# A change to a kernel

A Trainium2 kernel in Tile for eight cores. Each change is traced through the code before it is run; then its result is given, and at the end why.

## The inputs

From the reference program:

~~~python
D_MODEL = 1024
BATCH = 1
SEQ = 512
DEPTH = 1
DEC_BATCH = 1
DEC_SEQ = 512
PAST_LEN = 128
HEAD_DIM = 64
MIX_WIDTH = D_MODEL
A_WIDTH = MIX_WIDTH // 2
B_WIDTH = MIX_WIDTH - A_WIDTH
A_HEADS = A_WIDTH // HEAD_DIM
A_KV_HEADS = A_HEADS // 4
A_GROUP = A_HEADS // A_KV_HEADS
B_HEADS = B_WIDTH // HEAD_DIM
Q_BLOCK = 128
GRID_W = 64
WIN_ROWS = 8
WIN_COLS = 16
ROPE_THETA = 10000.0
ROPE_AXIS_DIM = HEAD_DIM // 2
D_FF = 4 * D_MODEL
EPS = 1e-6
IN_COLS = A_WIDTH + 2 * A_KV_HEADS * HEAD_DIM + 3 * B_WIDTH
kernel_name = "hybrid_gqa_axialrope_natten_encoder"
_drawn_inputs = setup_float32
def setup_float32(seed: int = 0) -> dict:
    key = jax.random.key(0)
    ks = jax.random.split(key, 16)
    f32 = jnp.float32
    def gain(k, shape):
        return (1.0 + 0.02 * jax.random.normal(k, shape)).astype(f32)
    def weight(k, shape, fan_in):
        return (jax.random.normal(k, shape) * fan_in ** -0.5).astype(f32)
    return {
        "x_prompt": jax.random.normal(ks[0], (BATCH, SEQ, D_MODEL), f32),
        "x_sample": jax.random.normal(ks[1], (DEC_BATCH, DEC_SEQ, D_MODEL), f32),
        "norm_attn_g": gain(ks[2], (DEPTH, D_MODEL)),
        "w_in": weight(ks[3], (DEPTH, D_MODEL, IN_COLS), D_MODEL),
        "q_norm_g": gain(ks[4], (DEPTH, HEAD_DIM)),
        "k_norm_g": gain(ks[5], (DEPTH, HEAD_DIM)),
        "nat_rel_bias": (0.1 * jax.random.normal(ks[6], (DEPTH, B_HEADS, 2 * WIN_ROWS - 1, 2 * WIN_COLS - 1))).astype(f32),
        "out_norm_a_g": gain(ks[7], (DEPTH, A_WIDTH)),
        "out_norm_b_g": gain(ks[8], (DEPTH, B_WIDTH)),
        "w_out": weight(ks[9], (DEPTH, MIX_WIDTH, D_MODEL), MIX_WIDTH),
        "norm_mlp_g": gain(ks[10], (DEPTH, D_MODEL)),
        "w_up": weight(ks[11], (DEPTH, D_MODEL, D_FF), D_MODEL),
        "w_down": weight(ks[12], (DEPTH, D_FF, D_MODEL), D_FF),
        "final_norm_g": gain(ks[13], (D_MODEL,)),
    }
def setup_float32(seed=0):
    import zlib
    import numpy as np
    out = dict(_drawn_inputs(seed))
    spreads = {}
    factors = {'q_norm_g': 5.538,
     'k_norm_g': 4.674,
     'out_norm_a_g': 5.317,
     'out_norm_b_g': 5.513,
     'norm_mlp_g': 3.856,
     'final_norm_g': 2.729}
    for name, (base, spread) in spreads.items():
        noise = np.random.default_rng([zlib.crc32(name.encode()), seed]).standard_normal(out[name].shape)
        drawn = base * np.exp(spread * noise) if base else spread * noise
        out[name] = __import__('jax').numpy.asarray(drawn.astype(out[name].dtype))
    for name, factor in factors.items():
        out[name] = (out[name] * factor).astype(out[name].dtype)
    return out
def setup_inputs():
    return {k: jnp.asarray(v).astype(jnp.bfloat16) for k, v in setup_float32(0).items()}
~~~

## The kernel

This version passes the check below.

~~~python
from contextlib import ExitStack
import numpy as np
import concourse.bass as bass
from concourse import mybir
BF = mybir.dt.bfloat16
FH = mybir.dt.float16
F32 = mybir.dt.float32
ACTF = mybir.ActivationFunctionType
OP = mybir.AluOpType
AX = mybir.AxisListType
EPS = 1e-6
BIG = 1e30
GROUPS = [list(range(8))]
def input_shard_spec():
    eight = ("core_a", "core_b", "hbm")
    return {
        "nat_rel_bias": (None, eight, None, None),
        "w_up": (None, None, eight),
        "w_down": (None, eight, None),
    }
def _tables():
    p = np.arange(128)
    pos = np.zeros((128, 4, 2))
    for j in range(4):
        n = j * 128 + p
        pos[:, j, 0] = (n % 64) // 8
        pos[:, j, 1] = (n // 64) * 8 + n % 8
    fr = 10000.0 ** (-np.arange(16, dtype=np.float32) / 16)
    ang = pos[:, :, :, None] * fr
    cos = np.concatenate([np.cos(ang)] * 2, axis=2).reshape(128, 4, 64)
    sin = np.concatenate([-np.sin(ang), np.sin(ang)], axis=2).reshape(128, 4, 64)
    ident = np.eye(128)
    rev = ident[::-1]
    same = (p[:, None] // 4 == p[None, :] // 4) / 1024
    q = 127 - p
    qc = (q // 64) * 8 + q % 8
    delta = np.arange(32)[None, :] - qc[:, None] - 8
    ok = (delta >= -8) & (delta <= 7)
    mask = np.where(ok, 0.0, -1.0)[:, None, :].repeat(8, axis=1).reshape(128, 256)
    a = np.concatenate([ident, cos.reshape(128, 256), sin.reshape(128, 256), mask, rev, same], axis=1)
    return np.ascontiguousarray(a.astype(np.float16))
def kernel(tc, ins, outs):
    nc = tc.nc
    T, V, S, G, SP = nc.tensor, nc.vector, nc.scalar, nc.gpsimd, nc.sync
    consts = nc.inline_tensor(_tables(), name="consts")
    relpad = nc.dram_tensor("relpad", [1, 512], BF)
    relexp = nc.dram_tensor("relexp", [16, 15, 32], BF)
    zeros = nc.inline_tensor(np.zeros((1, 64), np.uint16), name="zeros")[:, :].bitcast(BF)
    with (tc.sbuf_pool(name="sb", bufs=1) as sb, tc.sbuf_pool(name="wk", bufs=2) as wk,
          tc.psum_pool(name="ps", bufs=4) as psp):
        def ps(shape, dt=F32, tag="mm"):
            return psp.tile(shape, dt, tag=tag, name="ps_" + tag)
        def t(shape, dt, name):
            return sb.tile(shape, dt, name=name)
        hT = [t([128, 8, 8, 64], BF, f"hT{s}") for s in range(2)]
        rsT = t([8, 2, 128], F32, "rsT")
        xgT = [t([128, 8, 8, 64], BF, f"xgT{s}") for s in range(2)]
        Y = [t([128, 2, 4, 64], BF, f"Y{s}") for s in range(2)]
        pieces = (((0, 2), (2, 2)), ((0, 2), (2, 1), (3, 1)))
        mo = [[t([64 * n, 8, 256], BF, f"mo{s}{b}") for b, n in pieces[s]] for s in range(2)]
        go = [[t([64 * n, 8, 256], BF, f"go{s}{b}") for b, n in pieces[s]] for s in range(2)]
        cst = t([128, 256 * 3 + 128 * 3], FH, "cst")
        gin_b = t([128, 8], BF, "gin_b")
        graw = t([128, 2, 64], BF, "graw")
        x = t([128, 1024], BF, "x")
        w = t([128, 8, 3, 2, 64], BF, "w")
        trev = t([128, 8, 32], BF, "trev")
        wo = t([128, 8, 1024], BF, "wo")
        wu = t([128, 8, 512], BF, "wu")
        wd = t([128, 4, 1024], BF, "wd")
        go_b = t([128, 8], BF, "go_b")
        gm_b = t([128, 8], BF, "gm_b")
        gf = t([128, 256], BF, "gf")
        win = ins["w_in"][0].rearrange("(p kb) c -> p kb c", kb=8)
        SP.dma_start(out=cst[:], in_=consts[:, :])
        G.dma_start(out=graw[:, 0], in_=bass.AP(ins["q_norm_g"], 0, [[0, 128], [1, 64]]))
        G.dma_start(out=graw[:, 1], in_=bass.AP(ins["k_norm_g"], 0, [[0, 128], [1, 64]]))
        G.dma_start(out=gin_b[:], in_=ins["norm_attn_g"].rearrange("o (p kb) -> p (o kb)", kb=8))
        pid = nc.partition_id()
        for s, nm in ((0, "x_prompt"), (1, "x_sample")):
            src = ins[nm].rearrange("o (r c) f -> (o r) c f", r=8)[:, bass.ds(pid * 8, 8), :]
            (S if s else SP).dma_start(out=x[s * 64:(s + 1) * 64, :], in_=src)
        S.preload_act_table_set("natural_log_exp_and_others")
        def load_w(cols):
            for m, b, lo, width in cols:
                idx = pid // 4 if width == 128 else pid
                SP.dma_start(out=w[:, :, m, b, :], in_=win[:, :, lo:lo + width][:, :, bass.ds(idx * 64, 64)])
        load_w(((0, 0, 0, 512), (1, 0, 512, 128), (0, 1, 768, 512), (1, 1, 1280, 512)))
        G.dma_start(out=relpad[:, 0:8], in_=zeros[:, 0:8])
        G.dma_start(out=relpad[:, 473:512], in_=zeros[:, 0:39])
        G.dma_start(out=relpad[:, 8:473], in_=ins["nat_rel_bias"].rearrange("o h a b -> (o h) (a b)"))
        def late_loads(after):
            for tile, src in ((wo[:, 0:4, :], ins["w_out"][0, 0:512, :].rearrange("(r dh) o -> r dh o", dh=4)),
                              (wo[:, 4:8, :], ins["w_out"][0, 512:1024, :].rearrange("(r dh) o -> r dh o", dh=4)),
                              (wu[:], ins["w_up"][0].rearrange("(kb p) c -> p kb c", p=128)),
                              (wd[:], ins["w_down"][0].rearrange("(kb p) c -> p kb c", p=128))):
                G.tensor_copy(out=tile[0:1, 0, 0:1], in_=after)
                SP.dma_start(out=tile, in_=src)
            for m, nm in ((0, "out_norm_a_g"), (1, "out_norm_b_g")):
                G.dma_start(out=go_b[:, m * 4:m * 4 + 4], in_=ins[nm].rearrange("o (r dh) -> r (o dh)", dh=4))
            G.dma_start(out=gm_b[:], in_=ins["norm_mlp_g"].rearrange("o (kb p) -> p (o kb)", p=128), allow_slow_non_contiguous=True)
            G.dma_start(out=gf[:], in_=bass.AP(ins["final_norm_g"], 0, [[0, 32], [256, 4], [1, 256]]))
        gqk = t([128, 2, 2, 2, 16], BF, "gqk")
        def const_tile(val, name):
            c = t([128, 1], F32, name)
            V.memset(c[:], val)
            return c
        eps = const_tile(EPS, "eps")
        zero = const_tile(0.0, "zero")
        ones = t([128, 128], BF, "ones")
        V.memset(ones[:], 1.0 / 512)
        warm = t([128, 512], BF, "warm")
        V.memset(warm[:], 0.0)
        identb = t([128, 128], BF, "identb")
        identh = cst[:, 0:128]
        identf = t([128, 128], F32, "identf")
        cosc = cst[:, 128:384].rearrange("p (j d) -> p j d", j=4)
        sinc = cst[:, 384:640].rearrange("p (j d) -> p j d", j=4)
        revb = t([128, 128], BF, "revb")
        same = t([128, 128], F32, "same")
        mask = t([128, 256], F32, "mask")
        tabC = t([128, 4, 2, 64], FH, "tabC")
        tabS = t([128, 4, 2, 64], FH, "tabS")
        kz = [[t([128, 512], FH, f"kz{m}{s}") for s in range(2)] for m in range(2)]
        bias_e = t([128, 2, 2, 8, 8], BF, "bias_e")
        def rstd(out, ss, scale=1.0):
            S.activation(out, ss, ACTF.Ln, bias=eps[0:ss.shape[0]], scale=scale)
            S.activation(out, out, ACTF.Exp, bias=zero[0:ss.shape[0]], scale=-0.5)
        cc_ctx = tc.collective(replica_groups=GROUPS, sems=26,
                               shared_outs=[a[:] for a in hT + [rsT] + xgT + Y + mo[0] + mo[1] + go[0] + go[1]])
        with cc_ctx as cc:
            sems = iter(cc.sems)
            def send(out, in_, **kw):
                sem = next(sems)
                inc = cc.remote_dma_broadcast_einops(out, in_, remote_sem=sem, **kw)
                cc.wait_inc(sem, inc, acquire=[out])
            junk = t([128, 1024], BF, "junk")
            ss0 = t([128, 1], F32, "ss0")
            rs0 = t([128, 1], F32, "rs0")
            rsmine = t([1, 2, 2, 64], F32, "rsmine")
            hmine = t([128, 8, 2, 64], BF, "hmine")
            wf = t([128, 8, 3, 2, 64], FH, "wf")
            bias_s = t([128, 8, 32], BF, "bias_s")
            ginq = t([128, 8], BF, "ginq")
            E = mybir.EngineType
            order = ExitStack()
            order.enter_context(tc.manual_schedule(engines={E.PE, E.DVE, E.Activation, E.SP, E.Pool}))
            if True:
                V.tensor_copy(out=identb[:], in_=identh)
                V.tensor_copy(out=identf[:], in_=identh)
                def warmup(n):
                    wps = ps([128, 512])
                    for _ in range(n):
                        T.matmul(wps[:], lhsT=warm[:, 0:128], rhs=warm[:], start=True, stop=True)
                def fold(cols):
                    for m, b in cols:
                        src = w[:, :, m, b, :]
                        g_ = ginq if (m, b) == (0, 1) else gin_b
                        if m < 2 and b == 0:
                            for h in range(2):
                                V.tensor_tensor(out=wf[:, :, m, 0, h * 32:h * 32 + 32].rearrange("p k (a f) -> p k a f", a=2),
                                                in0=src.rearrange("p k (a h f) -> p k h a f", a=2, h=2)[:, :, h],
                                                in1=g_[:].unsqueeze(2).unsqueeze(3).to_broadcast([128, 8, 2, 16]), op=OP.mult)
                        else:
                            (G if m == 2 else V).tensor_tensor(out=wf[:, :, m, b, :], in0=src, in1=g_[:].unsqueeze(2).to_broadcast([128, 8, 64]), op=OP.mult)
                V.tensor_scalar(ginq[:], gin_b[:], 0.125, None, OP.mult)
                warmup(8)
                tps = ps([128, 8, 128], BF, "ax")
                for kb in range(8):
                    T.transpose(tps[:, kb, :], x[:, kb::8], identb[:])
                for kh in range(2):
                    o_ = hmine[:, kh * 4:kh * 4 + 4].rearrange("p k s t -> p (k s t)")
                    i_ = tps[:, kh * 4:kh * 4 + 4, :].rearrange("p k t -> p (k t)")
                    if kh:
                        S.copy(o_, i_)
                    else:
                        V.tensor_copy(out=o_, in_=i_)
                S.activation(junk[:], x[:], ACTF.Square, accum_out=ss0[:])
                for kh in range(2):
                    send(hT[0][:, kh * 4:kh * 4 + 4], hmine[:, kh * 4:kh * 4 + 4, 0, :], repeat="R p k t -> S p k R t")
                rstd(rs0[:], ss0[:], 1.0 / 1024)
                fold(((0, 0), (1, 0), (0, 1), (1, 1)))
                warmup(6)
                rps = ps([1, 128], F32, "ax")
                T.matmul(rps[:], lhsT=rs0[:], rhs=identf[:], start=True, stop=True)
                V.tensor_copy(out=rsmine[:], in_=rps[:].rearrange("p (s t) -> p s t", s=2).unsqueeze(2).to_broadcast([1, 2, 2, 64]))
                V.tensor_copy(out=w[0:1, 0, 2, :, 0:1], in_=rsmine[:, :, 0, 0:1])
                load_w(((2, 0, 640, 128), (2, 1, 1792, 512)))
                send(rsT[:], rsmine[:].rearrange("p s d t -> p s (d t)"), repeat="R p s t -> S (R p) s t")
                for kh in range(2):
                    send(hT[1][:, kh * 4:kh * 4 + 4], hmine[:, kh * 4:kh * 4 + 4, 1, :], repeat="R p k t -> S p k R t")
                G.dma_start(out=relexp[:, :, :], in_=bass.AP(relpad, 0, [[1, 16], [31, 15], [1, 32]]))
                for m in range(2):
                    for s in range(2):
                        G.memset(kz[m][s][(1 - m) * 64:(2 - m) * 64, :], 0.0)
                G.memset(bias_e[:], -BIG)
                for m in range(2):
                    V.tensor_scalar(gqk[:, m], graw[:, m].rearrange("p (a h f) -> p h a f", a=2, h=2), 1.0 if m else 0.125, None, OP.mult)
                    gg = gqk[:, m].rearrange("p h a f -> p (h a f)")
                    V.tensor_tensor(out=tabC[:, :, m, :], in0=cosc,
                                    in1=gg.unsqueeze(1).to_broadcast([128, 4, 64]), op=OP.mult)
                    for h in range(2):
                        V.tensor_tensor(out=tabS[:, :, m, h * 32:h * 32 + 32],
                                        in0=sinc[:, :, h * 32:h * 32 + 32],
                                        in1=gg[:, 32 - h * 32:64 - h * 32].unsqueeze(1).to_broadcast([128, 4, 32]), op=OP.mult)
                V.tensor_copy(out=revb[:], in_=cst[:, 896:1024])
                V.tensor_copy(out=same[:], in_=cst[:, 1024:1152])
                V.tensor_scalar(mask[:], cst[:, 640:896], BIG, None, OP.mult)
            for i2 in range(2):
                SP.dma_start(out=trev[i2 * 64:(i2 + 1) * 64], in_=bass.AP(relexp, 8 * 480 * i2, [[32, 8], [480, 8], [1, 256]]))
            late_loads(hT[0][0:1, 4, 0, 0:1])
            yt = [[t([128, 4, 64], BF, f"yt{s}{a}") for a in range(2)] for s in range(2)]
            yT = [[t([64, 512], BF, f"yT{s}{a}") for a in range(2)] for s in range(2)]
            qk = [t([128, 4, 2, 2, 64], FH, f"qk{s}") for s in range(2)]
            vv = [t([128, 4, 2, 66], BF, f"vv{s}") for s in range(2)]
            for s in range(2):
                G.memset(vv[s][:, :, :, 64:66], 1.0)
            qT = [t([128, 512], FH, f"qT{s}") for s in range(2)]
            qTe = [t([128, 2, 64], FH, f"qTe{s}") for s in range(2)]
            rsc = t([128, 2, 4], F32, "rsc")
            def run(g, n=100):
                for _ in range(n):
                    if next(g, 1) == 1:
                        return False
                return True
            pj = {}
            def part(s, j, lo, hi, c0, c1):
                if (s, j) not in pj:
                    pj[s, j] = ps([128, 512])
                for kb in range(lo, hi):
                    T.matmul(pj[s, j][:, c0:c1], lhsT=hT[s][:, kb, 2 * j:2 * j + 2, :].rearrange("p R t -> p (R t)"),
                             rhs=wf[:, kb].rearrange("p a b d -> p (a b d)")[:, c0:c1], start=kb == 0, stop=kb == 7)
            def evac_qk(s, j):
                S.activation(qk[s][:, j].rearrange("p a b d -> p (a b d)"), pj[s, j][:, 0:256], ACTF.Copy, scale=rsc[:, s, j:j + 1])
            def project0():
                for j in range(4):
                    part(0, j, 0, 4, 0, 256)
                rp = ps([128, 2, 8], F32, "ax")
                for s in range(2):
                    T.matmul(rp[:, s, :], lhsT=rsT[:, s, :], rhs=identf[0:8, 0:8], start=True, stop=True)
                for o in range(2):
                    V.tensor_copy(out=rsc[o * 64:o * 64 + 64], in_=rp[o * 64:o * 64 + 64, :, o::2])
                for j in range(4):
                    part(0, j, 4, 8, 0, 256)
                    evac_qk(0, j)
                yield
            def project1():
                for j in range(4):
                    part(1, j, 0, 4, 0, 256)
                    if j == 3:
                        yield
                    part(1, j, 4, 8, 0, 256)
                    yield
                    evac_qk(1, j)
                    yield
            def project_v(s):
                p = ps([128, 4, 2, 64])
                for j in range(4):
                    for kb in range(8):
                        T.matmul(p[:, j].rearrange("p a d -> p (a d)"), lhsT=hT[s][:, kb, 2 * j:2 * j + 2, :].rearrange("p R t -> p (R t)"),
                                 rhs=wf[:, kb, 2].rearrange("p b d -> p (b d)"), start=kb == 0, stop=kb == 7)
                    yield
                if s:
                    V.tensor_tensor(out=vv[s][:, :, :, 0:64], in0=p[:], in1=rsc[:, s].unsqueeze(2).unsqueeze(3).to_broadcast([128, 4, 2, 64]), op=OP.mult)
                else:
                    for j in range(4):
                        S.activation(vv[s][:, j, :, 0:64], p[:, j], ACTF.Copy, scale=rsc[:, s, j:j + 1])
                yield
            def rope(s):
                e = G if s else V
                h = []
                for jp in range(2):
                    js = slice(2 * jp, 2 * jp + 2)
                    xa = qk[s][:, js, :, 0, :]
                    sq = wk.tile([128, 2, 2, 64], BF, name="sq")
                    t1 = wk.tile([128, 2, 2, 64], FH, name="t1")
                    t2 = wk.tile([128, 2, 2, 64], FH, name="t2")
                    rr = wk.tile([128, 2, 2], F32, name="rr")
                    h.append((xa, sq, t1, t2, rr))
                    e.tensor_tensor(out=sq[:], in0=xa, in1=xa, op=OP.mult)
                    if not s:
                        V.tensor_reduce(out=rr[:], in_=sq[:], axis=AX.X, op=OP.add)
                        rstd(rr[:], rr[:], 1.0 / 64)
                    e.tensor_tensor(out=t1[:], in0=xa, in1=tabC[:, js], op=OP.mult)
                    for hf in range(2):
                        (G if jp else e).tensor_tensor(out=t2[:, :, :, hf * 32:hf * 32 + 32], in0=xa[:, :, :, 32 - hf * 32:64 - hf * 32],
                                        in1=tabS[:, js, :, hf * 32:hf * 32 + 32], op=OP.mult)
                    if s:
                        yield
                for xa, sq, t1, t2, rr in h:
                    if s:
                        V.tensor_reduce(out=rr[:], in_=sq[:], axis=AX.X, op=OP.add)
                        rstd(rr[:], rr[:], 1.0 / 64)
                    e.tensor_tensor(out=t1[:], in0=t1[:], in1=t2[:], op=OP.add)
                    if s:
                        yield
                    e.tensor_tensor(out=xa, in0=t1[:], in1=rr[:].unsqueeze(3).to_broadcast([128, 2, 2, 64]), op=OP.mult)
                yield
                pq = ps([128, 4, 128], FH, "ax")
                pk = ps([128, 4, 128], FH, "ax")
                for jj in ((0, 1), (2, 3)):
                    c_ = slice(jj[0] * 128, jj[0] * 128 + 256)
                    for j in jj:
                        T.transpose(pk[:, j, :], qk[s][:, j, 1].rearrange("p b d -> p (b d)"), identh)
                    for j in jj:
                        T.transpose(pq[:, j, :], qk[s][:, j, 0].rearrange("p b d -> p (b d)"), identh)
                    if s == 0:
                        S.copy(kz[0][s][0:64, c_], pk[0:64].rearrange("p j t -> p (j t)")[:, c_])
                        V.tensor_copy(out=qT[s][:, c_], in_=pq[:].rearrange("p j t -> p (j t)")[:, c_])
                        yield
                if s:
                    S.copy(kz[0][s][0:64, :], pk[0:64].rearrange("p j t -> p (j t)"))
                    yield
                    V.tensor_copy(out=qT[s][:], in_=pq[:].rearrange("p j t -> p (j t)"))
                    yield
                S.copy(kz[1][s][64:128, :], pk[64:128].rearrange("p j t -> p (j t)"))
                V.tensor_copy(out=qTe[s][:], in_=pq[:].rearrange("p j (b t) -> p (j b) t", b=2)[:, ::7, :])
                yield
            def bias_tables():
                G.tensor_tensor(out=bias_s[:].rearrange("p a b -> p (a b)"), in0=trev[:].rearrange("p a b -> p (a b)"),
                                in1=mask[:], op=OP.add)
                for lo in range(2):
                    half = 1 - lo
                    for blk in range(2):
                        G.tensor_copy(out=bias_e[half * 64:half * 64 + 64, lo, blk], in_=trev[half * 64:half * 64 + 64, :, 8 + blk * 8:16 + blk * 8])
            class Unit:
                def __init__(u, s, a, i):
                    u.s, u.a, u.i = s, a, i
                def scores(u):
                    s, i = u.s, u.i
                    p = u.p = ps([128, 2, 256])
                    if u.a:
                        T.matmul(p[:].rearrange("p a k -> p (a k)"), lhsT=qT[s][:, i * 128:(i + 1) * 128], rhs=kz[0][s][:], start=True, stop=True)
                        return
                    for jj in range(2):
                        j = i * 2 + jj
                        if j < 3:
                            brhs = bias_s[:].rearrange("p r (b c) -> p b r c", c=8)
                            q_ = qT[s][:, 64 + 128 * j:192 + 128 * j]
                            k_ = kz[1][s][:, 128 * j:128 * j + 256]
                        else:
                            brhs = bias_e[:].rearrange("p l b r c -> p (l b r c)")
                            q_ = qTe[s][:].rearrange("p a b -> p (a b)")
                            k_ = kz[1][s][:].rearrange("p (a b) -> p a b", b=128)[:, ::3, :]
                        T.matmul(p[:, jj, :], lhsT=revb[:], rhs=brhs, start=True, stop=False)
                        T.matmul(p[:, jj, :], lhsT=q_, rhs=k_, start=False, stop=True)
                def softmax(u):
                    p = u.p
                    u.P = wk.tile([128, 512], FH, name="P", tag="P", bufs=4)
                    nm = wk.tile([128, 2], F32, name="nm", tag="nm", bufs=4)
                    if u.a:
                        V.tensor_reduce(out=nm[:, 0:1], in_=p[:].rearrange("p a k -> p (a k)"), axis=AX.X, op=OP.max, negate=True)
                        S.activation(u.P[:], p[:].rearrange("p a k -> p (a k)"), ACTF.Exp, bias=nm[:, 0:1])
                        return
                    V.tensor_reduce(out=nm[:], in_=p[:], axis=AX.X, op=OP.max, negate=True)
                    for jj in range(2):
                        S.activation(u.P[:, jj * 256:jj * 256 + 256], p[:, jj, :], ACTF.Exp, bias=nm[:, jj:jj + 1])
                def transpose(u, act):
                    pt = ps([128, 4, 128], FH, "ax")
                    for k in range(4):
                        T.transpose(pt[:, k, :], u.P[:, k * 128:(k + 1) * 128], identh)
                    u.PT = wk.tile([128, 4, 128], FH, name="PT", tag="PT", bufs=3)
                    if act:
                        S.copy(u.PT[:], pt[:])
                    else:
                        V.tensor_copy(out=u.PT[:], in_=pt[:])
                def values(u):
                    s, i, PT = u.s, u.i, u.PT
                    y = ps([128, 2, 66], F32, "ax")
                    rc = wk.tile([128, 2], F32, name="rc", tag="rc", bufs=4)
                    if u.a:
                        for kt in range(4):
                            T.matmul(y[:, 0, 0:65], lhsT=PT[:, kt, :], rhs=vv[s][:, kt, 0, 0:65], start=kt == 0, stop=kt == 3)
                        V.reciprocal(rc[:, 0:1], y[:, 0, 64:65])
                        V.tensor_scalar(yt[s][0][:, i, :], y[:, 0, 0:64], rc[:, 0:1], None, OP.mult)
                        return
                    for jj in range(2):
                        j = i * 2 + jj
                        kts = (j, j + 1) if j < 3 else (0, 3)
                        for k in range(2):
                            T.matmul(y[:, jj, 0:65], lhsT=PT[:, jj * 2 + k, :], rhs=vv[s][:, kts[k], 1, 0:65], start=k == 0, stop=k == 1)
                    V.reciprocal(rc[:], y[:, :, 64])
                    V.tensor_tensor(out=yt[s][1][:, 2 * i:2 * i + 2, :], in0=y[:, :, 0:64],
                                    in1=rc[:].unsqueeze(2).to_broadcast([128, 2, 64]), op=OP.mult)
            def ship(s, m):
                yp = ps([64, 512], BF, "ax")
                for i in range(4):
                    if m == 0:
                        o_ = yp[:, i * 128:(i + 1) * 128]
                    elif i < 3:
                        o_ = yp[:, 64 + 128 * i:192 + 128 * i]
                    else:
                        o_ = yp[:].rearrange("p (a b) -> p a b", b=64)[:, ::7, :]
                    T.transpose(o_, yt[s][m][:, i, :], identb[:])
                S.copy(yT[s][m][:], yp[:])
                send(Y[s][:, m], yT[s][m][:].rearrange("p (S t) -> p S t", S=8),
                     rearrange="R (dl dh) S t -> S (R dl) dh t", sizes=dict(dh=4))
            def units(s):
                return [Unit(s, True, i) for i in range(4)] + [Unit(s, False, i) for i in range(2)]
            x1mine = [t([128, 8, 64], BF, f"x1mine{s}") for s in range(2)]
            x1r = [[t([64 * n, 256], BF, f"x1r{s}{b}") for b, n in pieces[s]] for s in range(2)]
            r2 = [t([128, len(pieces[s])], F32, f"r2{s}") for s in range(2)]
            acc = [t([128, len(pieces[s])], F32, f"acc{s}") for s in range(2)]
            for s in range(2):
                G.memset(acc[s][:], 0.0)
            def wout(s):
                sq = wk.tile([128, 2, 4, 64], BF, name="sqy", bufs=1)
                Yn = wk.tile([128, 2, 4, 64], BF, name="Yn")
                for m in range(2):
                    V.tensor_tensor(out=sq[:, m], in0=Y[s][:, m], in1=Y[s][:, m], op=OP.mult)
                    G.tensor_tensor(out=Yn[:, m], in0=Y[s][:, m], in1=go_b[:, m * 4:m * 4 + 4].unsqueeze(2).to_broadcast([128, 4, 64]), op=OP.mult)
                    yield
                p = ps([128, 2, 64], F32, "ax")
                for m in range(2):
                    for dh in range(4):
                        T.matmul(p[:, m, :], lhsT=ones[:], rhs=sq[:, m, dh, :], start=dh == 0, stop=dh == 3)
                rb = wk.tile([128, 2, 64], F32, name="rb")
                rstd(rb[:], p[:])
                yield
                for m in range(2):
                    V.tensor_tensor(out=Yn[:, m], in0=Yn[:, m], in1=rb[:, m].unsqueeze(1).to_broadcast([128, 4, 64]), op=OP.mult)
                yield
                xg = wk.tile([128, 8, 64], BF, name="xg")
                for oh in range(2):
                    p = ps([128, 4, 64])
                    for o4 in range(4):
                        ob = oh * 4 + o4
                        T.matmul(p[:, o4, :], lhsT=x[:, ob * 128:(ob + 1) * 128], rhs=identb[:, s * 64:s * 64 + 64], start=True, stop=False)
                        for k in range(8):
                            T.matmul(p[:, o4, :], lhsT=wo[:, k, ob * 128:(ob + 1) * 128], rhs=Yn[:, k // 4, k % 4, :], start=False, stop=k == 7)
                    sl = slice(oh * 4, oh * 4 + 4)
                    V.tensor_tensor(out=xg[:, sl], in0=p[:], in1=gm_b[:, sl].unsqueeze(2).to_broadcast([128, 4, 64]), op=OP.mult)
                    S.copy(x1mine[s][:, sl], p[:])
                    send(xgT[s][:, sl], xg[:, sl, :], repeat="R p k t -> S p k R t")
                    yield
            def row_sums(a):
                n = a.shape[0]
                p = ps([n, a.shape[1]], F32, "ax")
                T.matmul(p[:], lhsT=same[0:n, 0:n], rhs=a, start=True, stop=True)
                return p
            def residual(s):
                p = ps([64, 8, 128], BF, "ax")
                for kb in range(8):
                    T.transpose(p[:, kb, :], x1mine[s][:, kb, :], identb[:])
                x1n = wk.tile([64, 1024], BF, name="x1n", bufs=1)
                S.copy(x1n[:], p[:].rearrange("p k f -> p (k f)"))
                for i, (b, n) in enumerate(pieces[s]):
                    SP.dma_start(out=x1r[s][i][:], in_=x1n[b * 16:(b + n) * 16, :])
                yield
                for i, (b, n) in enumerate(pieces[s]):
                    S.activation(junk[0:64 * n, 0:256], x1r[s][i][:], ACTF.Square, accum_out=acc[s][0:64 * n, i:i + 1])
                yield
                p = row_sums(acc[s][:])
                V.tensor_scalar(r2[s][:], p[:], EPS, None, OP.add)
                V.reciprocal(r2[s][:], r2[s][:])
                yield
            uT = [t([128, 4, 4, 8, 16], BF, f"uT{s}") for s in range(2)]
            def up(s):
                for f in range(4):
                    p = ps([128, 512])
                    for kb in range(8):
                        T.matmul(p[:], lhsT=wu[:, kb, f * 128:(f + 1) * 128], rhs=xgT[s][:, kb].rearrange("p R t -> p (R t)"), start=kb == 0, stop=kb == 7)
                    r = wk.tile([128, 512], F32, name="relu", tag="relu", bufs=2)
                    S.activation(r[:], p[:], ACTF.Relu)
                    if s == 0:
                        yield
                    rv = r[:].rearrange("p (R b t) -> p R b t", R=8, b=4)
                    V.tensor_tensor(out=uT[s][:, f].rearrange("p b R t -> p R b t"), in0=rv, in1=rv, op=OP.mult)
                    yield
            def down(s):
                for b in range(4):
                    dn = wk.tile([128, 4, 256], BF, name="dn", bufs=3)
                    for q in range(2):
                        p = ps([128, 512])
                        for f in range(4):
                            T.matmul(p[:], lhsT=uT[s][:, f, b].rearrange("p R t -> p (R t)"),
                                     rhs=wd[:, f, q * 512:(q + 1) * 512], start=f == 0, stop=f == 3)
                        o_ = dn[:, q * 2:q * 2 + 2, :].rearrange("p a n -> p (a n)")
                        if q or (s == 1 and b >= 2):
                            S.copy(o_, p[:])
                        else:
                            V.tensor_copy(out=o_, in_=p[:])
                    i = [k for k, (lo, n) in enumerate(pieces[s]) if lo <= b][-1]
                    lo = (b - pieces[s][i][0]) * 64
                    send(mo[s][i][lo:lo + 64, :, :], dn[:], rearrange="R (S t) q n -> S (t q) R n", sizes=dict(t=16))
                    yield
            def finish(s, i):
                b, n = pieces[s][i]
                P = 64 * n
                x2 = wk.tile([128, 256], F32, name="x2")
                if (s, i) == (1, 0):
                    dsum = wk.tile([128, 256], F32, name="dsum")
                    V.tensor_reduce(out=dsum[:], in_=mo[s][i][:].rearrange("p R n -> p n R"), axis=AX.X, op=OP.add)
                    tot = dsum[:]
                elif s == 0:
                    h4 = wk.tile([128, 4, 256], F32, name="h4", bufs=1)
                    dsum = wk.tile([128, 256], F32, name="dsum")
                    G.tensor_tensor(out=h4[:], in0=mo[s][i][:, 0:4], in1=mo[s][i][:, 4:8], op=OP.add)
                    G.tensor_tensor(out=h4[:, 0:2], in0=h4[:, 0:2], in1=h4[:, 2:4], op=OP.add)
                    G.tensor_tensor(out=dsum[:], in0=h4[:, 0], in1=h4[:, 1], op=OP.add)
                    tot = dsum[:]
                else:
                    p = ps([P, 256], F32, "ax")
                    for R in range(8):
                        T.matmul(p[:], lhsT=identb[0:P, 0:P], rhs=mo[s][i][:, R, :], start=R == 0, stop=R == 7)
                    tot = p[:]
                if s == 0:
                    yield
                V.scalar_tensor_tensor(x2[0:P], tot, r2[s][0:P, i:i + 1], x1r[s][i][:], OP.mult, OP.add)
                ac = wk.tile([128, 1], F32, name="acc2")
                if s:
                    V.tensor_tensor_reduce(junk[0:P, 0:256], x2[0:P], x2[0:P], 1.0, 0.0, OP.mult, OP.add, accum_out=ac[0:P])
                else:
                    S.activation(junk[0:P, 0:256], x2[0:P], ACTF.Square, accum_out=ac[0:P])
                yield
                pr = row_sums(ac[0:P])
                r3 = wk.tile([128, 1], F32, name="r3")
                rstd(r3[0:P], pr[:])
                fo = t([P, 256], BF, f"fo{s}{b}")
                V.scalar_tensor_tensor(fo[:], x2[0:P], r3[0:P], gf[0:P], OP.mult, OP.mult)
                send(go[s][i][:], fo[:], repeat="R p n -> S p R n")
                yield
                dst = outs[s][0].rearrange("(r R c) (q n) -> r (c q) R n", r=8, R=8, q=4)
                for r in range(2 * n):
                    (S if (s, i) == (1, 2) and r % 2 else SP).dma_start(out=dst[b * 2 + r], in_=go[s][i][r * 32:r * 32 + 32])
                yield
            p0, p1, r0, r1 = project0(), project1(), rope(0), rope(1)
            w0, w1 = wout(0), wout(1)
            u0, u1 = up(0), up(1)
            d0, d1 = down(0), down(1)
            n0, n1 = residual(0), residual(1)
            f = {(s, i): finish(s, i) for s in range(2) for i in range(len(pieces[s]))}
            def seq(*gs):
                for g in gs:
                    run(g, 1)
            def go_(*gs):
                return [lambda g=g: run(g, 1) for g in gs]
            v0, v1 = project_v(0), project_v(1)
            run(p0)
            run(r0, 1)
            seq(p1, p1, p1, p1, p1, p1)
            run(r0, 1)
            run(p1, 1)
            run(r0)
            fold(((2, 0), (2, 1)))
            a, b = units(0), units(1)
            fill = {0: (p1, p1, r1, r1), 1: (v0, v0), 2: (v0, v0, v0), 3: (r1,), 4: (r1,), 5: (r1,), 8: (r1,)}
            for k in range(-1, 9):
                if k < 5:
                    a[k + 1].scores()
                if k in (5, 6):
                    run(v1, 1)
                if 0 <= k - 2 < 6:
                    a[k - 2].transpose(k in (3, 4, 7))
                if 0 <= k < 6:
                    a[k].softmax()
                if k == 0:
                    bias_tables()
                if k == 7:
                    ship(0, 0)
                seq(*fill.get(k, ()))
                if k >= 3:
                    a[k - 3].values()
            ship(0, 1)
            run(r1, 1)
            b[0].scores()
            b[0].softmax()
            run(r1, 1)
            b[1].scores()
            run(v1, 2)
            run(w0, 3)
            b[1].softmax()
            b[0].transpose(True)
            b[2].scores()
            warmup(1)
            run(w0, 1)
            run(v1)
            b[2].softmax()
            run(w0)
            b[1].transpose(True)
            b[0].values()
            b[3].scores()
            b[3].softmax()
            b[2].transpose(False)
            b[1].values()
            b[4].scores()
            b[4].softmax()
            b[3].transpose(True)
            b[2].values()
            b[5].scores()
            b[5].softmax()
            run(n0, 1)
            run(u0, 1)
            b[4].transpose(False)
            b[3].values()
            run(u0, 2)
            b[5].transpose(False)
            b[4].values()
            ship(1, 0)
            run(u0, 2)
            b[5].values()
            run(u0, 2)
            run(n0, 1)
            ship(1, 1)
            run(u0, 1)
            seq(w1, d0, n0, w1, w1, d0, w1, w1, w1, f[0, 0], d0, d0, f[0, 0])
            seq(u1, f[0, 1], f[0, 0], u1, f[0, 1], u1, f[0, 0], f[0, 1], u1, n1)
            seq(d1, f[0, 1], d1, n1, n1, d1, f[1, 0], d1, f[1, 1], f[1, 0])
            seq(f[1, 2], f[1, 1], f[1, 0], f[1, 2], f[1, 1], f[1, 2])
            order.close()
~~~

## The check

Each version is built for the chip and then run in the instruction-level simulator with its race detector on. The run must end, and the outputs must be finite and agree with the reference within bounds. A version can fail by a data race, a semaphore race, a deadlock, NaN or inf, wrong values, a read of memory that it has not written, or a refusal by the build. The simulator fills memory that was never written with NaN and refuses most reads of bytes that still belong to an earlier tile. Tile gives a tile its slot at its first write; tiles of one tag take their slots in the order in which the code first writes them, while other ready work may be reordered; a deadlock over slots is found when the kernel is built. The race detector takes semaphore waits and drains, with what follows from them, as order. Queue order serves between TensorE's matmuls and transposes, except in the row-tile case below; on another engine it does not order a compute instruction's write after an earlier compute instruction's read, whatever the distance. It also counts as data races, when nothing orders them, two engines on one PSUM bank and 32-partition quadrant, reads included; two matmuls from different row tiles of one tiling mode into one bank and quadrant; and two Pool instructions in which different Q7 cores both read or both write the same 16 partitions, the cores being counted from each operand's start partition. A wait on an engine's compute instruction covers its earlier compute instructions. Most reads of SBUF or PSUM bytes last written under another tensor's name are refused, padding included.

## Change 1, to the kernel above

~~~diff
--- before.py
+++ after.py
@@ -461,11 +461,12 @@
                     for kb in range(8):
                         T.matmul(p[:], lhsT=wu[:, kb, f * 128:(f + 1) * 128], rhs=xgT[s][:, kb].rearrange("p R t -> p (R t)"), start=kb == 0, stop=kb == 7)
                     r = wk.tile([128, 512], F32, name="relu", tag="relu", bufs=2)
-                    S.activation(r[:], p[:], ACTF.Relu)
-                    if s == 0:
-                        yield
-                    rv = r[:].rearrange("p (R b t) -> p R b t", R=8, b=4)
-                    V.tensor_tensor(out=uT[s][:, f].rearrange("p b R t -> p R b t"), in0=rv, in1=rv, op=OP.mult)
+                    pv, rv = (a_[:].rearrange("p (R b t) -> p b R t", R=8, b=4) for a_ in (p, r))
+                    for b_ in (slice(0, 2), slice(2, 4)) if f == 3 else (slice(0, 4),):
+                        S.activation(rv[:, b_], pv[:, b_], ACTF.Relu)
+                        if s == 0 and f < 3:
+                            yield
+                        V.tensor_tensor(out=uT[s][:, f, b_], in0=rv[:, b_], in1=rv[:, b_], op=OP.mult)
                     yield
             def down(s):
                 for b in range(4):
@@ -600,11 +601,9 @@
             run(u0, 2)
             b[5].values()
             run(u0, 2)
-            run(n0, 1)
             ship(1, 1)
-            run(u0, 1)
-            seq(w1, d0, n0, w1, w1, d0, w1, w1, w1, f[0, 0], d0, d0, f[0, 0])
-            seq(u1, f[0, 1], f[0, 0], u1, f[0, 1], u1, f[0, 0], f[0, 1], u1, n1)
-            seq(d1, f[0, 1], d1, n1, n1, d1, f[1, 0], d1, f[1, 1], f[1, 0])
+            seq(w1, d0, n0, w1, d0, w1, n0, w1, w1, w1, f[0, 0], d0, n1, d0, f[0, 0])
+            seq(u1, f[0, 1], f[0, 0], u1, u1, f[0, 1], u1, n1, f[0, 0])
+            seq(d1, f[0, 1], n1, d1, f[0, 1], d1, f[1, 0], d1, f[1, 1], f[1, 0])
             seq(f[1, 2], f[1, 1], f[1, 0], f[1, 2], f[1, 1], f[1, 2])
             order.close()
~~~

### Trace

1. The hunks, in order.
 - Hunk 1, `up`: the flat `S.activation(r[:], p[:], ACTF.Relu)` becomes one through views `pv`, `rv` in order p b R t. For f = 3 it splits into two halves over b. The mult now writes `uT[s][:, f, b_]`. A yield of `up(0)` goes away at f = 3. Touched: `mm` PSUM tile, tag `relu` (bufs=2), `uT`.
 - Hunk 2, the driver: `run(n0, 1)` and the last `run(u0, 1)` go; three `seq` lines are reordered for w1, d0, n0, n1, f and u1. Touched: wk tags, the order of sends, `junk`, `r2`, `x1r`.

2. Shapes in hunk 1. `p` and `r` are [128, 512]. With R=8, b=4, t=16, the view is [128, 4, 8, 16], element steps 16, 64, 1. `uT[s]` is [128, 4, 4, 8, 16], so `uT[s][:, f, 0:2]` is [128, 2, 8, 16] contiguous, the same as `rv[:, 0:2]`. Does element (b, R, t) land where it did? The old output was `uT[s][:, f]` viewed "p b R t -> p R b t" against an input in order R b t, so (b, R, t) took r at R·64 + b·16 + t. The new input view has the same offset. The values match.

3. Are the operands legal? Each has the partition dim plus three free dims. The Trainium skill's page on DVE scalar operands gives tensor_tensor three 3-D patterns, and the old output of this mult already had three free dims. ScalarE reads fp32 PSUM and writes fp32 SBUF; the start offset of the second half is 32 elements, or 128 bytes, so it is aligned. Both SBUF inputs of the mult are the same AP, so their start quadrant agrees. As for Python, the conditional after `for b_ in` picks a tuple of slices, and the generator expression unpacks into exactly two names.

4. Does the f = 3 split race? The sequence is S writes `r` b 0:2, V reads it and writes `uT` b 0:2, S writes `r` b 2:4, V reads it. The halves are disjoint bytes although interleaved. If the tracker treats them as overlapping, the second Relu only waits for the first mult, which stands earlier in the code, so no cycle forms. `p` is read by S alone after the matmuls; V reads SBUF, so no two engines share the bank beyond the tracked matmul-to-Relu order. The halves b 0:2 and 2:4 cover all four b, so `down` finds every byte of `uT` written.

5. The count for `u0`. For s = 0, f = 0, 1, 2 yield twice and f = 3 once: 7. The driver runs 1 + 2 + 2 + 2 = 7. Step 7 does the f = 3 matmuls, both Relus and both mults, so deleting the last `run(u0, 1)` drops nothing. `d0` first runs in the next `seq`, after all of `uT[0]`. For s = 1 there is one yield per f, 4, and the second `seq` holds u1 four times, before the first d1.
 The `relu` slots: f = 2 is multiplied in step 6 before f = 3 takes a slot in step 7, so no slot is needed from a reader that comes later.

6. Does n0 still reach `r2[0]` in time? `residual` has three yields. One `run(n0, 1)` survives early, and the first `seq` holds n0 twice: 3. Trip 2 writes `acc[0]`, trip 3 writes `r2[0]`. f[0, 0] runs its G adds in its first trip and reads `r2[0]` in its second; both stand after the second n0. That order closes it.

7. w1 and n1. `wout` has 2 + 1 + 1 + 2 = 6 yields and the first `seq` has six w1. Trips 5 and 6 write `x1mine[1]` and send `xgT[1]`. n1's first trip, now in the first `seq` after f[0, 0] and a d0, transposes `x1mine[1]`, which is complete. `x1n` has bufs=1: the n0 tile was last read by the x1r DMAs of n0's first trip, far earlier. n1 occurs once in each of three `seq` lines, 3 in all. The third stands after the first d1 and before f[1, 0], whose first trip reads `r2[1]`.

8. d0 and the finishes. d0 appears four times; f[0, 0]'s first trip comes after d0 twice, which filled `mo[0][0]` with b = 0 and 1. f[0, 1] starts in the second `seq`, after all four d0. d1 appears four times in the third; f[1, 0] follows the third d1, f[1, 1] the fourth, f[1, 2] comes later still.
 Trips: f[0, 0] 2 + 2 = 4, f[0, 1] 2 + 2 = 4, f[1, 0] 2 + 1 = 3, f[1, 1] 1 + 2 = 3, f[1, 2] 3. With s = 0 needing four and s = 1 three, every output DMA is issued.

9. Slots in `finish`. `x2` and `acc2` have two slots, first written in trip 2 (s = 0) or trip 1 (s = 1). First writes go f[0, 0]; f[0, 1], after f[0, 0]'s third trip; f[1, 0], after f[0, 1]'s third trip at the head of the third `seq`; f[1, 1]; f[1, 2], after f[1, 0]'s second trip read its `x2` into `fo`. At most two are live, and each reuse follows its last reader in code order. `h4` (bufs=1) lives inside one trip. `dsum` (0, 1) is written while (0, 0)'s is already consumed. PSUM tiles of `wout`, `residual` and `finish` are all read within the trip that writes them.

10. Sends. Each takes `next(sems)`: 2 + 1 + 2 = 5, ships 4 (9), `wout` 4 (13), `down` 8 (21), `finish` 5 (26), equal to `sems=26`. Every core runs the same order, and every reader of `hT`, `Y`, `xgT`, `mo`, `go` stands after its send. Moving a send past another changes which semaphore it takes, not whether one is shared.

11. `junk`. The Square writers in the driver's trips stay in the order n0, f[0, 0], f[0, 1], n1, and V writes it in the s = 1 finishes. Nothing reads those bytes. The language leaves such write-after-write pairs to tracked dependencies, engine to engine and within one engine.

12. Weighing. All generator counts match their driver trips, and each moved block still precedes its first reader. The riskiest new access is the second Relu half writing into `r` while V squares the first. The disjoint slices `slice(0, 2), slice(2, 4)` close it, with the tracked reads of `rv[:, b_]` behind them. A small doubt remains about the builder's handling of a three-free-dim ScalarE PSUM pattern, whose offsets and steps are ordinary. The forecast is a pass.

Verdict before the run: it passes the check (chance of passing: 91 in 100).

### Result

The version passed the check.

## Why change 1 passed

A near version read memory that it had not written, or went out of bounds:

~~~text
concourse.bass_interp.WorkerFailure: Worker process crashed during simulation: 1 (exit code 1), 2 (exit code 1), 3 (exit code 1), 4 (exit code 1), 5 (exit code 1), 7 (exit code 1), 8 (exit code 1)
Worker 1 raised RuntimeError: Attempt to read data for sbuf tensor uT0_305 (id: 88) accessed memory that's uninitialized
(The other workers' errors are in this exception's `raised`, and on stderr.)
~~~

From that version to this one:

~~~diff
--- before.py
+++ after.py
@@ -601,7 +601,7 @@
             run(u0, 2)
             b[5].values()
-            run(u0, 1)
+            run(u0, 2)
             ship(1, 1)
-            seq(w1, d0, n0, w1, d0, w1, n0, w1, w1, f[0, 0], d0, n1, d0, f[0, 0])
+            seq(w1, d0, n0, w1, d0, w1, n0, w1, w1, w1, f[0, 0], d0, n1, d0, f[0, 0])
             seq(u1, f[0, 1], f[0, 0], u1, u1, f[0, 1], u1, n1, f[0, 0])
             seq(d1, f[0, 1], n1, d1, f[0, 1], d1, f[1, 0], d1, f[1, 1], f[1, 0])
~~~

The riskiest place is the count of `u0` trips. The change drops one yield of `up(0)` (`if s == 0 and f < 3:`), so the generator has 2 + 2 + 2 + 1 = 7 trips. The driver runs 1 + 2 + 2 + 2 = 7 before `ship(1, 1)`. The seventh does the f = 3 matmuls, both Relu halves and both squares, so `uT[0]` is full before the first `d0`, whose matmuls read `uT[s][:, f, b]` for every f.

The near version has `run(u0, 1)` after `b[5].values()`, 6 trips in all. The sixth ends after the f = 2 square, and no later line resumes `u0`, so `uT[0][:, 3]` has no writer. `down(0)` then reads it. The message names `uT0_305` as uninitialized, which agrees. The message gives no instruction, so the f = 3 matmul in `down` as the reader is likely.

The same diff adds a sixth `w1`. With five, the second half of `x1mine[1]` and its send are missing, a second fault of the near version that the message does not name (not run alone). This version has six trips for `wout(1)`.

The rule fits the message: most reads of bytes never written are refused. The trip counts come from the code.

The trace in hindsight. The forecast was right. Step 5 decided it: 7 yields of `u0` against 1 + 2 + 2 + 2 runs, which is the count the near version breaks. Step 7 closed the other one, six `w1` for six yields of `wout`. No count or order in it is false; in step 2, "the same as" holds for the shape only, since `rv[:, 0:2]` has element steps 16, 64, 1 and is not contiguous. Recounted: n0 three trips, n1 three, d0 four, d1 four, finishes 4, 4, 3, 3, 3, sends 26. Step 12 left a doubt about the ScalarE pattern with three free dims read from PSUM; the pass settles it for the build and the simulator, not for the chip. Step 11 rests on Tile tracking the write-after-write pairs on `junk`, and the pass agrees.

To carry over. When a change removes a yield from a generator or moves its driver calls, recount the yields against every call that resumes it, and check that the last piece is written before its first reader.
